# A change to a kernel

A Trainium2 kernel in raw Bass. Each change is traced through the code before it is run; then its result is given, and at the end why.

## The inputs

From the reference program:

~~~python
D_MODEL = 1024
BATCH = 1
SEQ = 256
DEPTH = 2
MIX_WIDTH = D_MODEL
GMLP_WIDTH = MIX_WIDTH // 2
N_GMLP_HEADS = 8
GMLP_HEAD_DIM = GMLP_WIDTH // N_GMLP_HEADS
CHUNK = 128
DIFF_WIDTH = MIX_WIDTH - GMLP_WIDTH
N_DIFF_HEADS = 4
DIFF_V_DIM = DIFF_WIDTH // N_DIFF_HEADS
DIFF_HEAD_DIM = DIFF_V_DIM // 2
BLOCK_Q = 128
IN_WIDTH = 2 * GMLP_WIDTH + 3 * DIFF_WIDTH
D_FF = ((8 * D_MODEL // 3 + 127) // 128) * 128
N_EXPERTS = 8
TOP_K = 2
D_FF_EXPERT = D_FF
N_DENSE = (DEPTH + 1) // 2
N_MOE = DEPTH // 2
N_MOD = 6
EPS = 1e-6
kernel_name = "hybrid_gmlp_diffattn_moe_adaln"
_drawn_inputs = setup_inputs
def setup_inputs(seed: int = 0) -> dict:
    key = jax.random.key(seed)
    ks = jax.random.split(key, 32)
    f32 = jnp.float32
    nrm = lambda k, shape, s: jax.random.normal(k, shape, f32) * s
    D = D_MODEL
    return {
        "x": nrm(ks[0], (BATCH, SEQ, D), 1.0),
        "c": nrm(ks[1], (BATCH, D), 1.0),
        "w_ada": nrm(ks[2], (DEPTH, D, N_MOD * D), 0.5 * D ** -0.5),
        "b_ada": nrm(ks[3], (DEPTH, N_MOD * D), 0.02),
        "norm1_g": 1.0 + nrm(ks[4], (DEPTH, D), 0.02),
        "norm2_g": 1.0 + nrm(ks[5], (DEPTH, D), 0.02),
        "w_in": nrm(ks[6], (DEPTH, D, IN_WIDTH), D ** -0.5),
        "w_out": nrm(ks[7], (DEPTH, MIX_WIDTH, D), MIX_WIDTH ** -0.5),
        "gmlp_vnorm_g": 1.0 + nrm(ks[8], (DEPTH, GMLP_WIDTH), 0.02),
        "gmlp_ws": nrm(ks[9], (DEPTH, N_GMLP_HEADS, CHUNK, CHUNK), CHUNK ** -0.5),
        "gmlp_bs": 1.0 + nrm(ks[10], (DEPTH, N_GMLP_HEADS, CHUNK), 0.1),
        "lam_q1": nrm(ks[11], (DEPTH, DIFF_HEAD_DIM), 0.1),
        "lam_k1": nrm(ks[12], (DEPTH, DIFF_HEAD_DIM), 0.1),
        "lam_q2": nrm(ks[13], (DEPTH, DIFF_HEAD_DIM), 0.1),
        "lam_k2": nrm(ks[14], (DEPTH, DIFF_HEAD_DIM), 0.1),
        "diff_subln_g": 1.0 + nrm(ks[15], (DEPTH, DIFF_V_DIM), 0.02),
        "ffn_w_gate": nrm(ks[16], (N_DENSE, D, D_FF), D ** -0.5),
        "ffn_w_up": nrm(ks[17], (N_DENSE, D, D_FF), D ** -0.5),
        "ffn_w_down": nrm(ks[18], (N_DENSE, D_FF, D), D_FF ** -0.5),
        "w_router": nrm(ks[19], (N_MOE, D, N_EXPERTS), D ** -0.5),
        "moe_w_gate": nrm(ks[20], (N_MOE, N_EXPERTS, D, D_FF_EXPERT), D ** -0.5),
        "moe_w_up": nrm(ks[21], (N_MOE, N_EXPERTS, D, D_FF_EXPERT), D ** -0.5),
        "moe_w_down": nrm(ks[22], (N_MOE, N_EXPERTS, D_FF_EXPERT, D), D_FF_EXPERT ** -0.5),
        "final_g": 1.0 + nrm(ks[23], (D,), 0.02),
    }
def setup_inputs(seed=0):
    import zlib
    import numpy as np
    out = dict(_drawn_inputs(seed))
    spreads = {}
    factors = {'norm1_g': 7.039,
     'norm2_g': 3.762,
     'gmlp_vnorm_g': 8.0,
     'lam_q1': 4.446,
     'lam_k1': 4.929,
     'lam_q2': 6.103,
     'lam_k2': 5.383,
     'diff_subln_g': 25.076,
     'final_g': 8.525}
    for name, (base, spread) in spreads.items():
        noise = np.random.default_rng([zlib.crc32(name.encode()), seed]).standard_normal(out[name].shape)
        drawn = base * np.exp(spread * noise) if base else spread * noise
        out[name] = __import__('jax').numpy.asarray(drawn.astype(out[name].dtype))
    for name, factor in factors.items():
        out[name] = (out[name] * factor).astype(out[name].dtype)
    return out
~~~

## The kernel

This version passes the check below. Parts that the changes do not touch are left out, as marked.

~~~python
import math
from contextlib import ExitStack
import numpy as np
import concourse.bass as bass
from concourse import mybir
from concourse.alu_op_type import AluOpType as ALU
ACT = mybir.ActivationFunctionType
AX = mybir.AxisListType
F32 = mybir.dt.float32
F32R = mybir.dt.float32r
I32 = mybir.dt.int32
U32 = mybir.dt.uint32
P = 128
D = 1024
KT = D // P
SEQ = 256
NT = SEQ // P
DEPTH = 2
GW = 512
NG = 8
GD = GW // NG
NH = 4
DV = 128
DH = 64
# ... lines 25 to 27 left out
FB = 256
NBLK = FF // FB
CB = 512
EPS = 1e-6
NEG = -1e30
RING = 11
NB = 3
NB_MOE = 6
CHUNK = 2048
# ... lines 37 to 39 left out
SLOTS = 96
# ... lines 41 to 45 left out
BY_HALF = [(0, 0), (1, 0), (0, 1), (1, 1)]
BY_TILE = [(0, 0), (0, 1), (1, 0), (1, 1)]
# ... lines 48 to 71 stand in the diff
                    s += [("gate", 0, b, 0), ("up", 0, b, 0)]
                if BESIDE_FFN[b]:
                    s.append(("ada", *BESIDE_FFN[b], 0))
# ... lines 75 to 87 left out
def trunk(nc, t, out):
    STREAM = chunk_stream()
    WHERE = {c: n for n, c in enumerate(STREAM)}
    ADA = [(c[1], c[2]) for c in STREAM if c[0] == "ada" and c[3] == 0]
    N0 = len(STREAM)
    EXPERT = expert_chunks()
# ... lines 94 to 110 left out
    with ctx:
# ... lines 112 to 121 left out
        raw = sb("raw", [P, RING, CHUNK])
        w_hi = sb("w_hi", [P, NB, SUB], F32R)
        w_lo = sb("w_lo", [P, NB, SUB], F32R)
        mod = sb("mod", [P, 6, D])
# ... lines 126 to 128 left out
        ones_r = sb("ones_r", [P, P], F32R)
        ident_r = sb("ident_r", [P, P], F32R)
        ident = ident_r[:, :].bitcast(F32)
# ... lines 132 to 135 left out
        ada_acc = sb("ada_acc", [P, 2, CB])
# ... lines 137 to 143 left out
        std = sb("std", [P, NT])
        rstd = sb("rstd", [P, NT])
# ... lines 146 to 151 left out
        hT_hi = sb("hT_hi", [P, KT, SEQ], F32R)
# ... lines 153 to 162 left out
        hT = sb("hT", [P, KT, SEQ], offset=base)
# ... lines 164 to 170 left out
        kT = sb("kT", [P, NH, SEQ], offset=at_mod + SC1 * D * 4)
# ... lines 172 to 177 left out
        h_tok = sb("h_tok", [P, NT, D], offset=zbase)
# ... lines 179 to 211 left out
        before = sb("before", [P, P], offset=o + FB * 4)
# ... lines 213 to 247 left out
        bank = [ctx.enter_context(nc.psum_tensor(f"bank{i}", [P, 512], F32)) for i in range(8)]
        def wait_quarter(engine, sems, stage, n):
            engine.wait_ge(sems[n % 2], 2 * stage + n // 2 + 1)
        def is_scale(i):
            return ADA[i][1] // 2 in (SC1, SC2)
# ... lines 253 to 263 stand in the diff
        def tr_bank(i, half, a):
# ... lines 265 to 273 left out
        def sum_bank(i):
# ... lines 275 to 280 stand in the diff
        def sem(name):
            return ctx.enter_context(nc.semaphore(name))
        chunk_in = [sem(f"chunk_in{i}") for i in range(RING)]
# ... lines 284 to 305 left out
        ada_mm = sem("ada_mm")
        ada_out = sem("ada_out")
        std_done = sem("std_done")
        h_scaled = sem("h_scaled")
        h_done = sem("h_done")
        h_own = sem("h_own")
        tr_mm = sem("tr_mm")
        tr_hi = sem("tr_hi")
        tr_lo = sem("tr_lo")
        in0_used = sem("in0_used")
        q_out = sem("q_out")
# ... lines 317 to 320 left out
        u_out = sem("u_out")
# ... lines 322 to 324 left out
        qk_out_a = sem("qk_out_a")
# ... lines 326 to 452 left out
        def _(sp):
# ... lines 454 to 457 left out
            sp.dma_start(gain[:, :], t["norm1_g"][0].partition_broadcast(P)).then_inc(gain0_in, 16)
            for n, c in enumerate(STREAM):
                if n >= RING:
                    ahead = n + 1 if c[0] == "gate" else n
                    if DIRECT[ahead - RING]:
                        sp.wait_ge(in0_used, direct_no(ahead - RING))
                    else:
# ... lines 465 to 471 stand in the diff
                  .then_inc(chunk_in[slot], 16)
                if n == 1:
                    sp.dma_start(x[:, :, :], t["x"][0].rearrange("(a p) d -> p a d", p=P)).then_inc(x_in, 16)
            def load_expert(e, turn):
                for j, (kind, b) in enumerate(EXPERT):
                    n = N0 + j
                    ahead = n + 1 if kind == "gate" else n
                    past = EXPERT[ahead - N0 - RING][0]
# ... lines 480 to 498 left out
        def _(pool):
# ... lines 500 to 511 left out
            pool.tensor_copy(ones_r[:, :], raw_ones[:, :]).then_inc(consts, 1)
# ... lines 513 to 515 left out
            def broadcast(dst, row, signal):
                pool.dma_start(dst, row.partition_broadcast(P)).then_inc(signal, 16)
            gains = [t["norm1_g"][0], t["norm2_g"][0], t["norm1_g"][1], t["norm2_g"][1], t["final_g"]]
# ... lines 519 to 530 stand in the diff
                    .then_inc(mixer_in, 16)
# ... lines 532 to 541 left out
            def v_scaled(layer):
                pool.wait_ge(vrstd_done, layer + 1)
                pool.wait_ge(vgain_in, 16 * (layer + 1))
                for a in range(NT):
                    va = z[:, a, GW:2 * GW]
                    vg = va.rearrange("p (g n) -> p g n", g=NG)
                    pool.tensor_tensor(vg, vg, gstat[:, NG * a:NG * a + NG].unsqueeze(2).to_broadcast([P, NG, GD]),
                                       ALU.mult).then_inc(v_step2, 1)
# ... lines 550 to 560 stand in the diff
            v_scaled(0)
            load_gain(2)
            pool.wait_ge(h_scaled, 5)
# ... lines 564 to 616 left out
        def _(act):
            steps = [0]
            def then(ins):
                steps[0] += 1
                ins.then_inc(act_step, 1)
                act.wait_ge(act_step, steps[0])
# ... lines 623 to 648 left out
            def row_square(i, a, half, junk):
# ... lines 650 to 652 left out
                if half == 0:
                    then(act.activation(mean0[:, a:a + 1], ssq[:, 0, a:a + 1], ACT.Identity,
                                        bias=eps_col[:, 0:1], scale=1.0 / D))
# ... lines 656 to 669 left out
            ada_no = [4]
            ada_seen = [4]
            def modulation_out(before_block=None):
                upto_block = ada_no[0] if before_block is None else before_block
                for i in range(ada_seen[0], upto_block):
                    if not is_scale(i):
                        act.wait_ge(ada_mm, i + 1)
                        act.activation(mod_block(i), sum_bank(i)[:, :], ACT.Copy).then_inc(ada_out, 1)
                ada_seen[0] = max(ada_seen[0], upto_block)
            def bias(i):
                layer, j = ADA[i]
                row = MOD_BLOCKS * layer + j
                if i >= 2:
                    act.wait_ge(bias_used, i - 1)
                act.activation(ada_bias[:, i % 2, :], b_rows[:, :], ACT.Copy, scale=ident[:, row:row + 1])\
                   .then_inc(bias_in, 1)
            def modulation_next():
                i = ada_no[0]
                ada_no[0] += 1
                modulation_out(i)
                if i + 2 < len(ADA):
                    bias(i + 2)
# ... lines 692 to 697 left out
            def transposed(i, half):
                act.wait_ge(tr_mm, 4 * i + 2 * half + 1)
                act.activation(hT[:, 4 * half:4 * half + 4, 0:P],
                               tr_bank(i, half, 0)[:, :].rearrange("p (k n) -> p k n", k=4), ACT.Copy).then_inc(tr_hi, 2)
# ... lines 702 to 721 left out
            for layer in range(DEPTH):
                if layer:
# ... lines 724 to 729 left out
                    row_square(2, 1, 1, h_tok)
                    tile_hi(3, 0, 1)
# ... lines 732 to 751 stand in the diff
                    if h >= 2:
                        act.wait_ge(at_mm, NH * layer + h - 1)
                    for m in range(2):
                        for a in range(NT):
                            cols = slice(0, P) if a == 0 else slice(P, 3 * P)
                            act.activation(prob(h, m, cols), score_bank(h, m)[:, cols], ACT.Exp,
                                           bias=st[:, 4 + 2 * m + a:5 + 2 * m + a], scale=DH ** -0.5,
                                           accum_out=st[:, 8 + 2 * m + a:9 + 2 * m + a]).then_inc(exp_done, 1)
                def head_out(h):
                    act.wait_ge(o_mm, NH * layer + h + 1)
                    for a in range(NT):
                        c0 = 2 * GW + DV * h
                        act.activation(z[:, a, c0:c0 + DV], bank[1][:, DV * a:DV * a + DV], ACT.Copy).then_inc(o_out, 1)
                    for a in range(NT):
                        c0 = 2 * GW + DV * h
# ... lines 767 to 769 left out
                def gates_gelu():
                    for a in range(NT):
                        c0 = CB * IN_ORDER[G_AT]
# ... lines 773 to 779 left out
                def head_roots():
                    act.wait_ge(osq_done, NT * NH * (layer + 1))
                    act.activation(gstat[:, 40:48], gstat[:, 32:40], ACT.Sqrt, bias=eps_col[:, 0:1],
                                   scale=1.0 / DV).then_inc(ostd_done, 1)
                def u_gelu():
                    block_done(U_AT)
# ... lines 786 to 792 stand in the diff
                    wait_chunk("out", n)
# ... lines 794 to 800 stand in the diff
                            modulation_out()
                    if piece == 6:
                        evacuate(Q_AT, q_out)
                    if piece == 8:
# ... lines 805 to 816 stand in the diff
                            act.activation(lam_exp[:, :, :], lam_sum[:, :, :], ACT.Exp).then_inc(lam_exps, 1)
# ... lines 818 to 837 left out
                head_out(3)
# ... lines 839 to 853 stand in the diff
                    row_square(1, 0, 0, h_tok)
                    row_square(1, 0, 1, h_tok)
                    row_square(1, 1, 0, h_tok)
# ... lines 857 to 970 left out
        def _(dve):
            steps = [0]
            def then(ins):
                steps[0] += 1
                ins.then_inc(dve_step, 1)
                dve.wait_ge(dve_step, steps[0])
# ... lines 977 to 984 left out
            ada_no = [0]
            ada_seen = [0]
            def modulation_out(upto_block=None):
                upto_block = ada_no[0] if upto_block is None else upto_block
                for i in range(ada_seen[0], upto_block):
                    layer, j = ADA[i]
                    src = sum_bank(i)
                    if is_scale(i):
                        dve.wait_ge(ada_mm, i + 1)
                        norm_no = 2 * layer + (j // 2 == SC2)
                        if norm_no == 0:
                            dve.wait_ge(gain0_in, 16)
                        else:
                            dve.wait_ge(gain_in, 16 * norm_no)
                        half = j % 2
                        dve.scalar_tensor_tensor(out=mod_block(i), in0=src[:, :], scalar=1.0,
                                                 in1=gain[:, CB * half:CB * half + CB], op0=ALU.add,
                                                 op1=ALU.mult).then_inc(ada_out, 1)
                        dve.wait_ge(ada_out, i + 1)
                        dve.sem_inc(gain_used, 1)
                    elif i < 4:
                        dve.wait_ge(ada_mm, i + 1)
                        dve.tensor_copy(mod_block(i), src[:, :]).then_inc(ada_out, 1)
                ada_seen[0] = max(ada_seen[0], upto_block)
            def ada_half(half, tiles=range(4)):
# ... lines 1010 to 1016 stand in the diff
                    dve.wait_ge(bias_in, i + 1)
                n = WHERE[("ada", layer, j, half)]
                dve.wait_ge(chunk_in[n % RING], landed(n))
                for q in tiles:
                    k = 4 * half + q
                    first = half == 0 and q == start
                    ins = dve.scalar_tensor_tensor(
                        out=acc, in0=raw[:, n % RING, CB * q:CB * q + CB], scalar=silu_c[:, k:k + 1],
                        in1=ada_bias[:, i % 2, :] if first else acc, op0=ALU.mult, op1=ALU.add)
                    if first:
                        ins.then_inc(bias_used, 1)
                        dve.wait_ge(bias_used, i + 1)
                    elif q < 3:
                        then(ins)
                    else:
                        ins.then_inc(split_done, 2)
                        dve.wait_ge(split_done, taken(n, 1))
                if half == 1 and tiles[-1] == 3:
                    ada_no[0] += 1
            def norm(i, a_piece, b_piece, dst, quarters=range(4)):
                order = BY_HALF if a_piece is not None else BY_TILE
                for n in quarters:
                    a, half = order[n]
                    if half == 0:
                        dve.wait_ge(std_done, NT * i + a + 1)
                        then(dve.reciprocal(rstd[:, a:a + 1], std[:, a:a + 1]))
                    cols = slice(CB * half, CB * half + CB)
                    by = gain[:, cols] if a_piece is None else mod[:, a_piece, cols]
                    dve.scalar_tensor_tensor(out=dst[:, a, cols], in0=x[:, a, cols], scalar=rstd[:, a:a + 1],
                                             in1=by, op0=ALU.mult, op1=ALU.mult)\
                       .then_inc(out_ready if a_piece is None else h_scaled, 1)
                    if b_piece is not None and n % 2:
                        dve.wait_ge(h_scaled, 4 * i + n + 1)
                        dve.tensor_tensor(dst[:, a, cols], dst[:, a, cols], mod[:, b_piece, cols], ALU.add).then_inc(h_own, 1)
# ... lines 1051 to 1066 left out
            def row_update(stage, order, n, src, piece):
# ... lines 1068 to 1076 left out
                dve.tensor_tensor(x[:, a, cols], x[:, a, cols], y_scaled[:, n % 2, :], ALU.add).then_inc((x_step, x_own)[a], 1)
            def transposed_lo(hi, lo, i, half):
                for a in range(NT):
                    dve.wait_ge(tr_hi, 4 * i + 2 * half + a + 1)
                    k0 = 4 * (1 - half if i in (1, 4) else half)
                    dve.tensor_tensor(lo[:, k0:k0 + 4, P * a:P * a + P],
                                      tr_bank(i, half, a)[:, :].rearrange("p (k n) -> p k n", k=4),
# ... lines 1084 to 1093 stand in the diff
                dve.tensor_copy(hT[:, 4 * half:4 * half + 4, P:2 * P],
                                tr_bank(i, half, 1)[:, :].rearrange("p (k n) -> p k n", k=4)).then_inc(tr_lo, 2)
            def in_lo(layer, piece):
                j, half, q = IN_ORDER[piece // 4], piece // 2 % 2, piece % 2
                n = WHERE[("in", layer, j, half)]
                split_lo(S_IN[layer] + piece, taken(n, q), raw[:, n % RING, q * SUB:(q + 1) * SUB], flat)
            def gu_lo(b, q):
                n = WHERE[("gate", 0, b, 0)]
# ... lines 1102 to 1131 stand in the diff
                        then(dve.tensor_tensor(lam_rows[:, 2 * i, :, :], lam_rows[:, 2 * i, :, :],
                                               lam_rows[:, 2 * i + 1, :, :], ALU.mult))
                        dve.tensor_reduce(lam_sum[:, i, :], lam_rows[:, 2 * i, :, :], axis=AX.X, op=ALU.add)\
# ... lines 1135 to 1142 left out
                def mixer_rows():
                    for g in range(2):
                        dve.wait_ge(ws_mm, 2 * layer + g + 1)
                        dve.tensor_tensor(wsT[:, 4 * g:4 * g + 4, :],
                                          bank[4 + g][:, :].rearrange("p (g n) -> p g n", g=4),
                                          upto[:, :].unsqueeze(1).to_broadcast([P, 4, P]), ALU.mult).then_inc(ws_out, 1)
                    dve.wait_ge(mixer_in, 48 * (layer + 1))
                    lam_init = 0.8 - 0.6 * math.exp(-0.3 * layer)
                    then(dve.tensor_scalar(subln[:, :], subln[:, :], 1.0 - lam_init, None, ALU.mult))
# ... lines 1152 to 1181 left out
                def head_turned(h):
# ... lines 1183 to 1185 left out
                    if h == 1:
                        dve.wait_ge(sc_mm, NH * (layer + 1))
                    dve.tensor_copy((aT, aT_odd)[h % 2][:, :], bank[7][:, 0:3 * P]).then_inc(at_out, 1)
                def out_lo(piece):
                    j, half = (piece // 2) % 2, 1 - piece // 4
                    n = WHERE[("out", layer, j, half)]
                    q = piece % 2
                    split_lo(S_OUT[layer] + piece, taken(n, q), raw[:, n % RING, q * SUB:(q + 1) * SUB], flat)
# ... lines 1194 to 1200 stand in the diff
                        copy_block(G_AT, g_out)
# ... lines 1202 to 1216 stand in the diff
                    if piece == 12:
# ... lines 1218 to 1240 left out
                dve.reciprocal(gstat[:, 0:16], gstat[:, 16:32]).then_inc(vrstd_done, 1)
                dve.wait_ge(ostd_done, layer + 1)
                dve.wait_ge(o_out, NT * NH * (layer + 1))
                then(dve.reciprocal(gstat[:, 48:56], gstat[:, 40:48]))
                for a in range(NT):
                    for h in range(NH):
                        oh = z[:, a, 2 * GW + DV * h:2 * GW + DV * h + DV]
# ... lines 1248 to 1253 stand in the diff
                for half in range(2):
                    dve.wait_ge(vm_mm, 2 * layer + half + 1)
                    for g in range(4):
                        gg = 4 * half + g
# ... lines 1258 to 1268 stand in the diff
                        dve.wait_ge(split_used, S_OUT[layer] + 6)
                    elif a == 0:
                        dve.wait_ge(out_tile, layer + 1)
                    else:
                        dve.wait_ge(split_used, S_OUT[layer] + 8)
# ... lines 1274 to 1291 stand in the diff
                    gu_lo(0, 1)
                    row_norm(1, 1, 0, 1, SC2, SH2, h_tok)
                    row_norm(1, 2, 1, 0, SC2, SH2, h_tok)
# ... lines 1295 to 1465 left out
            def mix_quarter(n):
                a, half = BY_TILE[n]
                cols = slice(CB * half, CB * half + CB)
                both = y_pairs[a][:, 0, cols]
# ... lines 1470 to 1494 left out
        def _(pe):
            def three(dst, a_hi, a_lo, b_hi, b_lo, first, last):
                pe.matmul(dst, a_hi, b_hi, start=first, stop=False)
                pe.matmul(dst, a_lo, b_hi, start=False, stop=False)
                return pe.matmul(dst, a_hi, b_lo, start=False, stop=last)
            ada_no = [4]
            def ada_first(i, half):
                dst = bank[7 - i % 2][:, :]
                if half == 0 and i >= 2:
# ... lines 1504 to 1516 stand in the diff
                layer, j = ADA[i]
                pe.wait_ge(split_done, taken(WHERE[("ada", layer, j, 1)], 1))
                pe.wait_ge(ada_out, i)
                pe.matmul(sum_bank(i)[:, :], ones_r[:, :].bitcast(F32), ada_acc[:, i % 2, :], start=True, stop=True)\
                  .then_inc(ada_mm, 1)
# ... lines 1522 to 1531 left out
            def h_transposes(i, norm_no, half):
                transposes(i, half, lambda a, k: h_tok[:, a, P * k:P * k + P],
                           lambda a: wait_quarter(pe, (h_done, h_own), norm_no, 2 * half + a))
            def tile_turned(i, a, half):
                wait_rows(pe, (h_done, h_own), i - 1, a, half)
                for k in range(4):
                    last = pe.transpose(tr_bank(i, half, a)[:, P * k:P * k + P],
                                        h_tok[:, a, P * (4 * half + k):P * (4 * half + k) + P], ident[:, :])
                last.then_inc(tr_mm, 1)
            def turned(layer, part):
# ... lines 1542 to 1558 stand in the diff
                    pe.wait_ge(ada_out, ada_no[0])
                    tile_turned(3, 0, 0)
                def scores(h):
                    for a in range(NT):
                        for m in range(2):
                            dst = score_bank(h, m)
# ... lines 1565 to 1593 left out
                def mixer_turned():
                    pe.wait_ge(mixer_in, 48 * (layer + 1))
                    for half in range(2):
                        for g in range(4):
# ... lines 1598 to 1603 stand in the diff
                    if a == 1 and t >= 1:
                        pe.wait_ge(done[t - 1], NT * layer + 1)
                def direct(t, sub, a, kk):
# ... lines 1607 to 1613 stand in the diff
                    pe.wait_ge(split_done, taken(WHERE[("in", layer, IN_ORDER[t], sub // 2)], sub % 2))
# ... lines 1615 to 1621 stand in the diff
                if layer:
                    pe.wait_ge(tr_lo, 4 * 3 + 1)
# ... lines 1624 to 1627 left out
                    pe.wait_ge(tr_lo, 4 * 3 + 3)
# ... lines 1629 to 1650 stand in the diff
                        pe.wait_ge(k_out, NT * (layer + 1))
                        pe.wait_ge(ws_out, 2 * (layer + 1))
                        turned(layer, 1)
                    if piece == 10:
                        pe.wait_ge(qk_out_a, 3 * (layer + 1))
# ... lines 1656 to 1673 left out
                    if piece == 19:
# ... lines 1675 to 1681 stand in the diff
                            n = WHERE[("in", 0, IN_ORDER[t], sub // 2)]
                            pe.wait_ge(chunk_in[n % RING], landed(n))
# ... lines 1684 to 1697 left out
                def mix_tile(a, k):
                    c0 = P * k if k < 4 else 2 * GW + P * (k - 4)
# ... lines 1700 to 1741 left out
                if BESIDE_IN[layer][4]:
                    ada_sum()
# ... lines 1744 to 1751 stand in the diff
                out_piece(7, [1])
# ... lines 1753 to 1940 left out
~~~

## The check

Each version is built for the chip and then run in the instruction-level simulator with its race detector on. The run must end, and the outputs must be finite and agree with the reference within bounds. A version can fail by a data race, a semaphore race, a deadlock, NaN or inf, wrong values, a read of memory that it has not written, or a refusal by the build. The simulator fills memory that was never written with NaN and refuses most reads of bytes that still belong to an earlier tile.

## Change 1, to the kernel above

~~~diff
--- before.py
+++ after.py
@@ -48,24 +48,34 @@
 SH1, SC1, G1, SH2, SC2, G2 = range(6)
 IN_ORDER = [2, 3, 4, 1, 0]
 Q_AT, K_AT, V_AT, G_AT, U_AT = range(5)
-BESIDE_IN = [[(0, 4), (0, 5), (0, 6), (0, 7), (0, 8)], [(1, 9), (1, 10), (1, 11), None, None]]
-BESIDE_OUT = [(0, 9), None]
+BESIDE_IN = [[(0, 4), (0, 5), (0, 6), (0, 7), (0, 8), (0, 9)], [(1, 9), (1, 10), (1, 11), None, None]]
 BESIDE_FFN = [(0, 10), (0, 11), (1, 0), (1, 1), (1, 2), (1, 3), (1, 4), (1, 5), (1, 6), (1, 7), (1, 8), None]
 FIRST_ADA = [2, 0, 3, 1]
+FIRST_TILE = [2, 2, 0, 2]
+START_READS = [(i, half) for i in range(4) if FIRST_TILE[i] for half in range(2)]
+IN_PIECES = [[(0, 0), (0, 1), (1, 0), (1, 1), (0, 2), (0, 3), (1, 2), (1, 3)] + [(t, s) for t in range(2, 5) for s in range(4)],
+             [(t, s) for t in range(5) for s in range(4)]]
+IN0_DONE = [3, 4, 6, 8, 10]
 WARM_HEAD, WARM_NORM, WARM_ROUTER, WARM_WAIT = 8, 16, 4, 8
 def chunk_stream():
-    s = [("ada", 0, j, half) for j in FIRST_ADA for half in range(2)]
+    s = [("ada", 0, j, half) for j in FIRST_ADA[:2] for half in range(2)]
+    for t in range(2):
+        s.append(("in", 0, IN_ORDER[t], 0))
+        s += [("ada", 0, FIRST_ADA[2 + t], half) for half in range(2)]
     for layer in range(DEPTH):
         for t, j in enumerate(IN_ORDER):
             for half in range(2):
+                if (layer, half) == (0, 0) and t < 2:
+                    continue
                 s.append(("in", layer, j, half))
-                if BESIDE_IN[layer][t]:
+                if layer == 0 and t < 3:
+                    s += [("ada", *BESIDE_IN[0][t if t < 2 else 2 + half], both) for both in range(2)]
+                elif layer == 0:
+                    s.append(("ada", *BESIDE_IN[0][t + 1], half))
+                elif BESIDE_IN[layer][t]:
                     s.append(("ada", *BESIDE_IN[layer][t], half))
         s += [("out", layer, 0, 1), ("out", layer, 1, 1)]
-        for j in range(2):
-            if BESIDE_OUT[layer]:
-                s.append(("ada", *BESIDE_OUT[layer], j))
-            s.append(("out", layer, j, 0))
+        s += [("out", layer, 0, 0), ("out", layer, 1, 0)]
         if layer == 0:
             for b in range(NBLK + 1):
                 if b < NBLK:
@@ -253,11 +263,15 @@
         def mod_block(i):
             piece, half = divmod(ADA[i][1], 2)
             return mod[:, piece, CB * half:CB * half + CB]
-        def in_bank(t, a):
+        def in_bank(layer, t, a):
+            if layer == 0 and t == K_AT:
+                return bank[2 + a]
             return bank[(2 * t + a) % 3]
         def score_bank(h, m):
             return bank[3 + 2 * (h % 2) + m]
-        def qk_bank(part, a):
+        def qk_bank(layer, part, a):
+            if layer == 0 and part == 0:
+                return bank[6 + a]
             return bank[(3, 6, 4, 5)[2 * part + a]]
         def out_bank(j, a):
             return bank[(1, 3, 0, 2)[2 * j + a]]
@@ -275,6 +289,8 @@
             layer, j = ADA[i]
             if i < 4:
                 return bank[7 - i % 2]
+            if (layer, j) in BESIDE_IN[0]:
+                return bank[(0, 0, 0, 2, 7, 7)[BESIDE_IN[0].index((layer, j))]]
             if (layer, j) in BESIDE_IN[layer][:3]:
                 return bank[(2 * BESIDE_IN[layer].index((layer, j)) + 1) % 3]
             return bank[7]
@@ -465,7 +481,9 @@
                         sp.wait_ge(split_done, freed(ahead - RING, STREAM[ahead - RING][0]))
                     for past in STREAM[max(n - RING, 0):ahead - RING + 1]:
                         if past[0] == "ada" and (past[1], past[2]) in ADA[:4]:
-                            sp.wait_ge(start_read, 2 * ADA.index((past[1], past[2])) + past[3] + 1)
+                            read = (ADA.index((past[1], past[2])), past[3])
+                            if read in START_READS:
+                                sp.wait_ge(start_read, START_READS.index(read) + 1)
                 slot, _ = slot_count(c[0], n)
                 src = chunk_source(c)
                 sp.dma_start(raw[:, slot, :].rearrange("p (k n) -> p k n", n=src.shape[2]), src)\
@@ -519,12 +537,6 @@
             def load_gain(i):
                 pool.wait_ge(gain_used, 2 * i)
                 broadcast(gain[:, :], gains[i], gain_in)
-            def shift_h(i, dst, piece, quarters=(0, 2)):
-                for n in quarters:
-                    a, half = BY_HALF[n]
-                    pool.wait_ge(h_scaled, 4 * i + n + 1)
-                    cols = slice(CB * half, CB * half + CB)
-                    pool.tensor_tensor(dst[:, a, cols], dst[:, a, cols], mod[:, piece, cols], ALU.add).then_inc(h_done, 1)
             def load_mixer(layer):
                 pool.dma_start(ws_raw[:, :, :], t["gmlp_ws"][layer].rearrange("g a b -> a g b")).then_inc(mixer_in, 16)
                 pool.dma_start(bsT[:, :], t["gmlp_bs"][layer].rearrange("g a -> a g"), allow_slow_non_contiguous=True)\
@@ -550,11 +562,11 @@
                     pool.wait_ge(v_step2, NT * layer + a + 1)
                     pool.tensor_tensor(va, va, vgain[:, :], ALU.mult).then_inc(v_done, 1)
             pool.wait_ge(consts, 6)
+            pool.wait_ge(ada_out, 4)
             for i, name in enumerate(("lam_q1", "lam_k1", "lam_q2", "lam_k2")):
                 broadcast(lam_rows[:, i, :, :], t[name].rearrange("l n -> (l n)"), lam_in)
             load_mixer(0)
             pool.dma_start(w_route[:, :, :], t["w_router"][0].rearrange("(k p) e -> p k e", p=P)).then_inc(route_in, 16)
-            shift_h(0, h_tok, SH1)
             load_gain(1)
             load_vgain(0)
             v_squares(0)
@@ -732,20 +744,21 @@
                     tile_hi(3, 1, 0)
                 else:
                     std_of_rows(0, h_tok)
-                    for i in range(2, 5):
-                        bias(i)
+                    bias(2)
+                    bias(3)
                     transposed(0, 0)
+                    bias(4)
                     bias(5)
                 def block_done(t):
                     if layer == 0:
-                        act.wait_ge(in0_used, 2 * (t + 1))
+                        act.wait_ge(in0_used, IN0_DONE[t])
                     else:
                         act.wait_ge(split_used, S_IN[layer] + 4 * (t + 1))
                 def evacuate(t, signal):
                     block_done(t)
                     c0 = CB * IN_ORDER[t]
                     for a in range(NT):
-                        act.activation(z[:, a, c0:c0 + CB], in_bank(t, a)[:, :], ACT.Copy).then_inc(signal, 1)
+                        act.activation(z[:, a, c0:c0 + CB], in_bank(layer, t, a)[:, :], ACT.Copy).then_inc(signal, 1)
                 def exponentials(h):
                     st = hstat[:, h % 2, :]
                     act.wait_ge(negmax, NH * layer + h + 1)
@@ -786,7 +799,7 @@
                     act.wait_ge(at_mm, NH * (layer + 1))
                     for a in range(NT):
                         c0 = CB * IN_ORDER[U_AT]
-                        act.activation(z[:, a, c0:c0 + CB], in_bank(U_AT, a)[:, :], ACT.Gelu_apprx_tanh).then_inc(u_out, 1)
+                        act.activation(z[:, a, c0:c0 + CB], in_bank(layer, U_AT, a)[:, :], ACT.Gelu_apprx_tanh).then_inc(u_out, 1)
                 def out_hi(piece):
                     j, half = (piece // 2) % 2, 1 - piece // 4
                     n = WHERE[("out", layer, j, half)]
@@ -794,7 +807,9 @@
                     q = piece % 2
                     split_hi(S_OUT[layer] + piece, raw[:, n % RING, q * SUB:(q + 1) * SUB], flat)
                 for piece in range(20):
-                    if piece >= 4 and piece % 4 == 0:
+                    if layer == 0 and piece in (4, 7, 11, 13, 16, 18):
+                        modulation_next()
+                    if layer and piece >= 4 and piece % 4 == 0:
                         if BESIDE_IN[layer][piece // 4 - 1]:
                             modulation_next()
                         else:
@@ -805,12 +820,12 @@
                         for a in range(NT):
                             act.wait_ge(qk_mm, 4 * layer + a + 1)
                             act.activation(qT[:, :, P * a:P * a + P],
-                                           qk_bank(0, a)[:, :].rearrange("p (h n) -> p h n", h=NH), ACT.Copy).then_inc(qk_out_a, 1)
+                                           qk_bank(layer, 0, a)[:, :].rearrange("p (h n) -> p h n", h=NH), ACT.Copy).then_inc(qk_out_a, 1)
                     if piece == 10:
                         evacuate(K_AT, k_out)
                     if piece == 12:
                         act.wait_ge(qk_mm, 4 * layer + NT + 2)
-                        act.activation(kT[:, :, P:2 * P], qk_bank(1, 1)[:, :].rearrange("p (h n) -> p h n", h=NH),
+                        act.activation(kT[:, :, P:2 * P], qk_bank(layer, 1, 1)[:, :].rearrange("p (h n) -> p h n", h=NH),
                                        ACT.Copy).then_inc(qk_out_a, 1)
                         if layer == 0:
                             act.wait_ge(lam_dots, 1)
@@ -839,15 +854,11 @@
                 head_roots()
                 u_gelu()
                 transposed_hi(hT_hi, 3 * layer + 1, 0)
-                if BESIDE_IN[layer][4]:
-                    modulation_next()
                 then(act.activation(scratch[:, :], eps_col[:, :], ACT.Sqrt))
                 for piece in range(2, 8):
                     out_hi(piece)
                     if piece == 3:
                         transposed_hi(hT_hi, 3 * layer + 1, 1)
-                    if piece == 6 and BESIDE_OUT[layer]:
-                        modulation_next()
                 modulation_out()
                 if layer == 0:
                     gu_hi(0, 0)
@@ -1010,7 +1021,7 @@
                 i = ada_no[0]
                 layer, j = ADA[i]
                 acc = ada_acc[:, i % 2, :]
-                start = 2 if i < 4 else 0
+                start = FIRST_TILE[i] if i < 4 else 0
                 if half == 0 and tiles[0] == start:
                     if i >= 2:
                         dve.wait_ge(ada_mm, i - 1)
@@ -1084,10 +1095,7 @@
                                       hi[:, k0:k0 + 4, P * a:P * a + P].bitcast(F32),
                                       ALU.subtract).then_inc(tr_lo, 1)
             def beside(i, piece):
-                if i == 0:
-                    if piece == 2:
-                        transposed(0, 1)
-                elif piece == 2:
+                if i and piece == 2:
                     tile_lo(i, 1, 1)
             def transposed(i, half):
                 dve.wait_ge(tr_mm, 4 * i + 2 * half + 2)
@@ -1102,30 +1110,53 @@
                 split_lo(S_FFN + split_in_block(b, q), taken(n, q), gu_raw(n, q), pairs)
             dve.wait_ge(silu_c_done, 1)
             dve.wait_ge(pool_step, 5)
-            for n in range(4):
-                for half in range(2):
-                    ada_half(half, (2, 3))
-                modulation_out(n)
-                if n == 2:
-                    dve.wait_ge(ada_out, 2)
-                    norm(0, SC1, SH1, h_tok, range(2))
+            def first_scaled(half):
+                cols = slice(CB * half, CB * half + CB)
+                dve.wait_ge(ada_out, 2 * half + 1)
+                for a in range(NT):
+                    if half == 0:
+                        dve.wait_ge(std_done, a + 1)
+                        then(dve.reciprocal(rstd[:, a:a + 1], std[:, a:a + 1]))
+                    dve.scalar_tensor_tensor(out=h_tok[:, a, cols], in0=x[:, a, cols], scalar=rstd[:, a:a + 1],
+                                             in1=mod[:, SC1, cols], op0=ALU.mult, op1=ALU.mult).then_inc(h_scaled, 1)
+            def first_shifted(half):
+                cols = slice(CB * half, CB * half + CB)
+                dve.wait_ge(ada_out, 2 * half + 2)
+                for a in range(NT):
+                    dve.wait_ge(h_scaled, 2 * half + a + 1)
+                    dve.tensor_tensor(h_tok[:, a, cols], h_tok[:, a, cols], mod[:, SH1, cols], ALU.add)\
+                       .then_inc((h_done, h_own)[a], 1)
+            ada_half(0, (2, 3))
+            ada_half(1, (2, 3))
+            modulation_out(1)
+            ada_half(0, (2, 3))
+            ada_half(1, (2, 3))
+            first_scaled(0)
+            modulation_out(2)
+            first_shifted(0)
             transposed(0, 0)
-            modulation_out()
+            ada_half(0, range(4))
+            ada_half(1, range(4))
+            modulation_out(3)
+            first_scaled(1)
+            ada_half(0, (2, 3))
+            ada_half(1, (2, 3))
+            modulation_out(4)
+            first_shifted(1)
+            transposed(0, 1)
             dve.wait_ge(consts, 6)
             for layer in range(DEPTH):
                 dve.wait_ge(ada_out, ada_no[0])
-                if layer == 0:
-                    norm(0, SC1, SH1, h_tok, range(2, 4))
                 def block_done(t):
                     if layer == 0:
-                        dve.wait_ge(in0_used, 2 * (t + 1))
+                        dve.wait_ge(in0_used, IN0_DONE[t])
                     else:
                         dve.wait_ge(split_used, S_IN[layer] + 4 * (t + 1))
                 def copy_block(t, signal):
                     block_done(t)
                     c0 = CB * IN_ORDER[t]
                     for a in range(NT):
-                        dve.tensor_copy(z[:, a, c0:c0 + CB], in_bank(t, a)[:, :]).then_inc(signal, 1)
+                        dve.tensor_copy(z[:, a, c0:c0 + CB], in_bank(layer, t, a)[:, :]).then_inc(signal, 1)
                 def lambda_dots():
                     dve.wait_ge(lam_in, 64)
                     for i in range(2):
@@ -1194,7 +1225,7 @@
                 for piece in range(20):
                     t, half, q = piece // 4, piece // 2 % 2, piece % 2
                     if piece % 4 == 0 and t >= 2:
-                        modulation_out(ada_no[0] - (1 if BESIDE_IN[layer][t - 1] else 0))
+                        modulation_out(ada_no[0] - (1 if layer == 0 or BESIDE_IN[layer][t - 1] else 0))
                     if piece == 14:
                         copy_block(V_AT, v_out)
                     if piece == 18:
@@ -1202,15 +1233,18 @@
                     if layer and piece > 1:
                         in_lo(layer, piece)
                     beside(3 * layer, piece)
-                    if BESIDE_IN[layer][t]:
+                    if piece == (8, 7)[layer]:
+                        mixer_rows()
+                    if layer == 0 and piece < 12:
+                        if piece >= 4:
+                            ada_half(piece % 2, range(4))
+                    elif layer == 0 or BESIDE_IN[layer][t]:
                         ada_half(half, (2 * q, 2 * q + 1))
-                    if piece == 3 and layer == 0:
+                    if piece == 6 and layer == 0:
                         lambda_dots()
-                    if piece == 7:
-                        mixer_rows()
                     if piece == 11:
                         dve.wait_ge(qk_mm, 4 * layer + NT + 1)
-                        dve.tensor_copy(kT[:, :, 0:P], qk_bank(1, 0)[:, :].rearrange("p (h n) -> p h n", h=NH))\
+                        dve.tensor_copy(kT[:, :, 0:P], qk_bank(layer, 1, 0)[:, :].rearrange("p (h n) -> p h n", h=NH))\
                            .then_inc(qk_out_v, 1)
                         if layer == 0:
                             lambdas()
@@ -1248,6 +1282,8 @@
                         dve.scalar_tensor_tensor(out=oh, in0=oh, scalar=gstat[:, 48 + NH * a + h:49 + NH * a + h],
                                                  in1=subln[:, :], op0=ALU.mult, op1=ALU.mult).then_inc(ob_done, 1)
                 transposed_lo(hT_hi, hT_lo, 3 * layer + 1, 0)
+                if layer == 0:
+                    modulation_out(ada_no[0] - 1)
                 out_lo(2)
                 out_lo(3)
                 dve.wait_ge(u_out, NT * (layer + 1))
@@ -1258,11 +1294,7 @@
                         ug = z[:, :, GD * gg:GD * gg + GD]
                         dve.scalar_tensor_tensor(out=ug, in0=bank[6 + half][:, 2 * GD * g:2 * GD * g + 2 * GD].rearrange("p (a n) -> p a n", a=NT),
                                                  scalar=bsT[:, gg:gg + 1], in1=ug, op0=ALU.add, op1=ALU.mult).then_inc(ua_done, 1)
-                if BESIDE_OUT[layer]:
-                    ada_half(0, (0, 1))
                 transposed_lo(hT_hi, hT_lo, 3 * layer + 1, 1)
-                if BESIDE_OUT[layer]:
-                    ada_half(0, (2, 3))
                 def out_update(order, n):
                     a, half = order[n]
                     if half == 0:
@@ -1274,18 +1306,14 @@
                     row_update(2 * layer, order, n, out_bank(half, a), G1)
                 for piece in range(4, 8):
                     out_lo(piece)
-                    if piece < 6 and BESIDE_OUT[layer]:
-                        ada_half(1, (0, 1) if piece == 4 else (2, 3))
                     if piece == 5:
-                        modulation_out(ada_no[0] - (1 if BESIDE_OUT[layer] else 0))
-                dve.wait_ge(ada_out, ada_no[0] - (1 if BESIDE_OUT[layer] else 0))
+                        modulation_out()
+                dve.wait_ge(ada_out, ada_no[0])
                 if layer == 0:
                     gu_lo(0, 0)
                     out_update(BY_TILE, 0)
-                    modulation_out()
                     out_update(BY_TILE, 1)
                     out_update(BY_TILE, 2)
-                    dve.wait_ge(ada_out, ada_no[0])
                     row_norm(1, 0, 0, 0, SC2, SH2, h_tok)
                     out_update(BY_TILE, 3)
                     tile_lo(2, 0, 0)
@@ -1504,13 +1532,15 @@
                     pe.wait_ge(ada_out, i - 1)
                 n = WHERE[("ada", *ADA[i], half)]
                 pe.wait_ge(chunk_in[n % RING], landed(n))
-                for q in range(2):
+                for q in range(FIRST_TILE[i]):
                     last = pe.matmul(dst, silu_b[:, half, q, :], raw[:, n % RING, CB * q:CB * q + CB],
                                      start=(half == 0 and q == 0), stop=False)
-                last.then_inc(start_read, 1)
+                if FIRST_TILE[i]:
+                    last.then_inc(start_read, 1)
                 if half == 1:
                     pe.wait_ge(split_done, taken(n, 1))
-                    pe.matmul(dst, ones_r[:, :].bitcast(F32), ada_acc[:, i % 2, :], start=False, stop=True).then_inc(ada_mm, 1)
+                    pe.matmul(dst, ones_r[:, :].bitcast(F32), ada_acc[:, i % 2, :], start=FIRST_TILE[i] == 0,
+                              stop=True).then_inc(ada_mm, 1)
             def ada_sum():
                 i = ada_no[0]
                 ada_no[0] += 1
@@ -1542,17 +1572,16 @@
                 for a in range(NT):
                     for h in range(NH):
                         c0 = 2 * GW + NH * DV * part + DV * h
-                        last = pe.transpose(qk_bank(part, a)[:, P * h:P * h + P], z[:, a, c0:c0 + DV], ident[:, :])
+                        last = pe.transpose(qk_bank(layer, part, a)[:, P * h:P * h + P], z[:, a, c0:c0 + DV], ident[:, :])
                     last.then_inc(qk_mm, 1)
             pe.wait_ge(consts, 6)
             pe.wait_ge(first_in, 16)
             pe.transpose(bank[6][:, 0:KT], c_rows[:, :], ident[0:KT, 0:KT]).then_inc(c_mm, 1)
             pe.wait_ge(silu_b_done, 1)
-            for n in range(4):
+            for n in range(2):
                 for half in range(2):
-                    if (n, half) == (3, 1):
-                        h_transposes(0, 0, 0)
                     ada_first(n, half)
+            h_transposes(0, 0, 0)
             for layer in range(DEPTH):
                 if layer:
                     keep_warm(WARM_NORM, 6)
@@ -1598,6 +1627,8 @@
                             last = pe.transpose(bank[4 + half][:, P * g:P * g + P], ws_raw[:, 4 * half + g, :], ident[:, :])
                         last.then_inc(ws_mm, 1)
                 def bank_free(t, a):
+                    if layer == 0 and t == K_AT:
+                        return
                     done = (q_out, k_out, v_out, g_out)
                     if a == 0 and t >= 2:
                         pe.wait_ge(done[t - 2], NT * (layer + 1))
@@ -1607,7 +1638,7 @@
                     n = WHERE[("in", 0, IN_ORDER[t], sub // 2)]
                     k = 2 * sub + kk
                     c0 = CB * (k % 4)
-                    return pe.matmul(in_bank(t, a)[:, :], hT[:, k, P * a:P * a + P], raw[:, n % RING, c0:c0 + CB],
+                    return pe.matmul(in_bank(layer, t, a)[:, :], hT[:, k, P * a:P * a + P], raw[:, n % RING, c0:c0 + CB],
                                      start=(k == 0), stop=(k == KT - 1))
                 def split_piece(piece, t, sub, a):
                     s = S_IN[layer] + piece
@@ -1615,7 +1646,7 @@
                     for kk in range(2):
                         k = 2 * sub + kk
                         cols = slice(CB * kk, CB * kk + CB)
-                        last = three(in_bank(t, a)[:, :], hT_hi[:, k, P * a:P * a + P],
+                        last = three(in_bank(layer, t, a)[:, :], hT_hi[:, k, P * a:P * a + P],
                                      hT_lo[:, k, P * a:P * a + P], hi_of(s)[:, cols], lo_of(s)[:, cols],
                                      k == 0, k == KT - 1)
                     return last
@@ -1629,22 +1660,31 @@
                     split_piece(0, 0, 0, 1).then_inc(split_used, 1)
                     split_piece(1, 0, 1, 1).then_inc(split_used, 1)
                 for piece in range(20):
-                    t, sub = piece // 4, piece % 4
-                    if sub == 1 and t in (1, 2, 3) and BESIDE_IN[layer][t - 1]:
+                    t, sub = IN_PIECES[layer][piece]
+                    if layer == 0 and piece == 2:
+                        ada_first(2, 0)
+                        ada_first(2, 1)
+                    if layer == 0 and piece == 3:
+                        ada_first(3, 0)
+                        ada_first(3, 1)
+                    if piece == (7, 5)[layer]:
+                        pe.wait_ge(q_out, NT * (layer + 1))
+                        ada_sum()
+                    if piece in (9, 13) or (layer, piece) == (0, 11):
                         pe.wait_ge((q_out, k_out, v_out)[t - 1], NT * (layer + 1))
                         ada_sum()
                     if layer == 0:
-                        if piece in (0, 2):
-                            pe.wait_ge(tr_hi, 2 + sub)
-                            pe.wait_ge(tr_lo, 2 + sub)
-                        if piece == 1:
+                        if piece == 4:
                             h_transposes(0, 0, 1)
+                        if piece in (0, 4):
+                            pe.wait_ge(tr_hi, 4 if piece else 2)
+                            pe.wait_ge(tr_lo, 4 if piece else 2)
                     elif piece == 2:
                         tile_turned(3, 1, 1)
                         pe.wait_ge(tr_lo, 4 * 3 + 4)
-                    if piece == 3:
+                    if piece == (8, 3)[layer]:
                         mixer_turned()
-                    if piece == 5:
+                    if piece == (7, 5)[layer]:
                         pe.wait_ge(q_out, NT * (layer + 1))
                         turned(layer, 0)
                     if piece == 9:
@@ -1675,7 +1715,7 @@
                         head_values(2)
                         head_map(3)
                     if sub == 0:
-                        if t >= 2 and BESIDE_IN[layer][t - 2]:
+                        if t >= (3, 2)[layer] and BESIDE_IN[layer][t - 2]:
                             pe.wait_ge(ada_out, ada_no[0])
                     if layer == 0:
                         if sub % 2 == 0:
@@ -1744,8 +1784,6 @@
                 pe.wait_ge(tr_lo, 4 * tr + 4)
                 out_piece(4)
                 out_piece(5)
-                if BESIDE_OUT[layer]:
-                    ada_sum()
                 out_piece(6, [0])
                 out_piece(7, [0]).then_inc(out_tile, 1)
                 out_piece(6, [1])
~~~

### Trace

1. Hunks in order.
- Constants: `BESIDE_OUT` goes, (0,9) joins `BESIDE_IN[0]`; `FIRST_TILE`, `START_READS`, `IN_PIECES`, `IN0_DONE` appear; `chunk_stream` is reordered.
- `in_bank` and `qk_bank` take `layer`: layer 0 K uses banks 2,3; transposed q uses banks 6,7. `sum_bank` uses 0,0,0,2,7,7 for i=4..9.
- SP: `start_read` indexed through `START_READS`.
- Pool: `shift_h` removed, wait on `ada_out` 4 added.
- ACT: bias order, `IN0_DONE`, `modulation_next` at 4,7,11,13,16,18, later calls removed.
- DVE: i=2 takes all tiles; `first_scaled`/`first_shifted`; ada halves at pieces 4..11; `mixer_rows` at 8; output-phase ada work removed.
- PE: `ada_first` zero-tile case, new piece order, sums at 7,9,11,13, output-phase sum removed.

2. Stream by hand. n=0,1 ada(0,2); 2,3 ada(0,0); 4 in q h0; 5,6 ada(0,3); 7 in k h0; 8,9 ada(0,1); 10 q h1; 11,12 ada 4; 13 k h1; 14,15 ada 5; 16 v h0; 17,18 ada 6; 19 v h1; 20,21 ada 7; 22 to 25 g with ada 8; 26 to 29 u with ada 9; 30 to 33 out. Every chunk occurs once. The direct chunks run q0,k0,q1,k1, so q is complete at count 3 and k at 4, as `IN0_DONE` says. `ADA` runs in the same index order as before.

3. Ring. n=15 overwrites chunk 4 and needs in0 count 1, after PE piece 1. n=18 needs count 2, after piece 3; n=21 needs count 3, after piece 5. None of those pieces needs a later chunk: piece 4 reads chunk 10 and piece 6 reads chunk 13. `START_READS` holds (0,0),(0,1),(1,0),(1,1),(3,0),(3,1); PE increments six times in that order. Chunks 5,6 have no PE reader, so DVE's `split_done` alone frees them. PE still waits on `chunk_in` for them. If chunk 16 is loading already, the count is at least the 16 of chunk 5, which DVE waited for before the slot was freed, so the wait is merely stale.

4. Start phase. DVE takes i=0 and i=1 on tiles 2,3. `modulation_out(1)` needs `ada_mm` 1; `first_scaled(0)` needs `ada_out` 1; `first_shifted(0)` needs `ada_out` 2 and `h_scaled` 1,2. It raises `h_done` and `h_own` to 1, which `h_transposes(0,0,0)` awaits. For i=2, `tiles[0]==start==0`, so DVE waits on `ada_mm` 1 and `bias_in` 3. ACT gives `bias(2)`, `bias(3)` before `transposed(0,0)`, with `bias_used` 1 and 2 already met. `bias(4)` needs 3, which i=2 gives; `bias(5)` needs 4, which i=3 gives.

5. Does PE reach i=2's sum? Pieces 0,1 need `tr_hi` 2, `tr_lo` 2 and chunk 4; DVE issues `transposed(0,0)` before i=2. Piece 2 then sums with `start=FIRST_TILE[i] == 0`, True, so bank 7 is overwritten rather than added to. `last` is guarded in the zero-tile case. i=3 waits on `ada_out` 2 for bank 6. DVE's `modulation_out(3)`, `first_scaled(1)`, i=3 and `modulation_out(4)` follow without needing piece 4. Then `first_shifted(1)` raises both counts to 2 and piece 4 transposes half 1. No cycle.

6. Where do half 1's transposes land while q (banks 0,1) and k (banks 2,3) are open? The body of `tr_bank` is left out. Half 0 is drained before piece 0. Banks 6,7 are free by piece 4, since `h_done` 2 implies `ada_out` 4. A half-1 location in 2,3 would hurt; the printed text neither shows nor excludes it. ACT's `transposed(0,1)` call is also in left-out lines.

7. Middle of layer 0. Piece 7 waits on `q_out` 2, then sums i=4 into bank 0, free of q. `turned(layer,0)` writes banks 6,7 after `ada_sum` waited on `ada_out` 4, so i=2,3 have been read. Piece 8 puts the mixer transposes in banks 4,5; DVE's `mixer_rows` at piece 8 reads them; PE piece 9 waits on `ws_out` before part 1 reuses 4,5. V a=0 uses bank 1 after `q_out`; a=1 uses bank 2 after `k_out` 1, exactly k's a=0. Bank 3 is read out by `k_out` 2 before piece 9, hence before the scores.

8. Sums i=5 at piece 9 and i=6 at piece 11 reuse bank 0; each waits on `ada_out` i, so ACT has read the previous one. ACT reads i=4 at piece 7, i=5 at 11, i=6 at 13. PE piece 10 waits for `qk_out_a` 3, given by ACT piece 12. ACT's piece 11 needs only `ada_mm` 6 (PE piece 9) and `bias_used` 7 (DVE piece 8). It moves.

9. PE piece 12 waits on `ada_out` 7, from ACT's piece 13, which needs `ada_mm` 7 (PE piece 11) and for `bias(9)` `bias_used` 8 (DVE piece 10). DVE i=7 needs `ada_mm` 6 and `bias_in` 8, both earlier. ACT's head work between 12 and 13 is partly left out. G a=0 then has bank 0, and a=1 bank 1 after `v_out` 1. i=7 enters bank 2 at piece 13 after `v_out` 2, and U waits on `ada_out` 8 at piece 16. U a=1 in bank 0 waits on `g_out` 1.

10. Late sums. The retained `if BESIDE_IN[layer][4]: ada_sum()` now does i=9; the earlier sum in the left-out lines does i=8, keeping six in all. i=8 is a scale, so ACT skips it and DVE reads it at the added `modulation_out(ada_no[0] - 1)` after `transposed_lo` half 0. That is the point matching the removed ACT call. PE's i=9 waits on `ada_out` 9. DVE reads i=9 at output piece 5, after PE's sum, which precedes output pieces 4,5. The wait protecting bank 7 against the value mixer is in left-out lines.

11. Counts. ACT's `ada_no` goes 4 to 10 in six calls, as does DVE's: i=4..7 at pieces 4..11, i=8 at 12..15, i=9 at 16..19. `bias(10)` and `bias(11)` need 9 and 10, given at DVE pieces 12 and 16. The removed BESIDE_OUT branches vanish on PE, ACT and DVE alike.

12. Pool and memory. Pool's new wait needs only DVE's four outputs and `gain0_in`, which SP issues. Lambda rows are wanted at DVE piece 6, mixer rows at PE piece 8, both later. `h_tok` shares its base with `z`; the first z write waits for count 3, after piece 5, hence after the half-1 transposes. `kT` sits on SC1, last read by `first_scaled(1)`, long before. SH2 and SC2 parts are written earlier than before, but layer 1 already holds them through attention, so attention scratch cannot live there.

13. Layer 1. (7,5), (8,7), (8,3) and (3,2) select the old values, and sums at 5, 9 and 13 match three non-None entries.

14. Weighing. No printed line yields a cycle, an unordered reuse or a missing producer. The riskiest access is k accumulating in banks 2,3 from piece 2 while half 1 is still to be transposed; its drain is closed by `k_out` and half 0's by `tr_hi`/`tr_lo` 2, but half 1's bank is unseen. The forecast is a pass, with that and bank 7's left-out wait as the remaining risk.

Verdict before the run: it passes the check (chance of passing: 80 in 100).

### Result

The version passed the check. It also gave the right result on a Trainium2 chip.

## Why change 1 passed

A near version deadlocked:

~~~text
DeadlockException: Deadlock detected!
simulate(): machine quiescent with 25 timeline(s) still parked — deadlock:
  core 0 I-1064: parked on SemWait { wait: SyncWait { sync_type: semaphore, id: 133, ant_name: Some("ada_mm"), wait_mode: sem_ge_imm, wait_value: Some(6), wait_reg: None }, receive_overhead_ns: 8 }
  core 0 I-200: parked on SemWait { wait: SyncWait { sync_type: semaphore, id: 142, ant_name: Some("in0_used"), wait_mode: sem_ge_imm, wait_value: Some(5), wait_reg: None }, receive_overhead_ns: 0 }
[cut]
~~~

From that version to this one:

~~~diff
--- before.py
+++ after.py
@@ -808,5 +808,5 @@
                     split_hi(S_OUT[layer] + piece, raw[:, n % RING, q * SUB:(q + 1) * SUB], flat)
                 for piece in range(20):
-                    if layer == 0 and piece in (4, 7, 9, 11, 13, 17):
+                    if layer == 0 and piece in (4, 7, 11, 13, 16, 18):
                         modulation_next()
                     if layer and piece >= 4 and piece % 4 == 0:
~~~

The easiest place to break is the point in layer 0 where ACT takes up `modulation_next()`. The third call has i=6, so `modulation_out(6)` reads i=5 after `act.wait_ge(ada_mm, i + 1)`, that is `ada_mm` 6. PE makes that sixth increment in the `ada_sum()` of its piece 9, where (t, sub) is (2, 1) and the wait before it is `k_out` at 2. ACT itself raises `k_out`, in `if piece == 10: evacuate(K_AT, k_out)`.

With `piece in (4, 7, 11, 13, 16, 18)` the third call follows that evacuation, so the order is `k_out` 2, `ada_mm` 6, then piece 11. With `(4, 7, 9, 11, 13, 17)` ACT waits at piece 9 for a sum that needs its own piece 10. The message prints a wait on `ada_mm` for 6 and names no engine: the line may be ACT's, or DVE's, whose `ada_half` for i=7 at piece 10 waits for the same count. Both need the sum of PE piece 9. The parked `in0_used` wait for 5 fits: the fifth direct chunk is V's first half, finished only by PE piece 9. It is likely SP's wait. The later moves, 11 to 13, 13 to 16 and 17 to 18, were not run separately.

The rule comes from the code and the message: an in-order stream must not wait for a result that needs its own later increment.

The trace in hindsight. The forecast was right. Steps 8 and 9 decided it, by placing ACT's reads at pieces 7, 11 and 13. Step 8 is thin at the key place: it names PE piece 9 as the source of `ada_mm` 6 but does not add that this piece waits on `k_out` 2 from ACT piece 10, one piece before the wait. Steps 6, 9 and 10 rested partly on left-out lines: the body of `tr_bank`, part of ACT's head work, and the wait protecting bank 7. The pass settles those for the simulator; the right result on the chip is one more run, not a proof of every order.

To carry over. When calls that wait are re-spaced among an engine's pieces, follow each awaited count to its producer's own waits, and check that none is raised by a later piece of the waiting engine.
